# A change to a kernel

A Trainium2 kernel in Tile for eight cores. Each change is traced through the code before it is run; then its result is given, and at the end why.

## The inputs

From the reference program:

~~~python
D_MODEL = 1024
BATCH = 1
SEQ = 512
DEPTH = 1
DEC_BATCH = 1
DEC_SEQ = 1024
PAST_LEN = 128
GRID_W = 64
NA_HEADS = 8
NA_HEAD_DIM = D_MODEL // 16
NA_WIDTH = NA_HEADS * NA_HEAD_DIM
NA_KH_MAX = 8
NA_KW = 16
GLA_HEADS = 4
GLA_KEY_WIDTH = D_MODEL // 4
GLA_VAL_WIDTH = D_MODEL // 2
GLA_DK = GLA_KEY_WIDTH // GLA_HEADS
GLA_DV = GLA_VAL_WIDTH // GLA_HEADS
GLA_GATE_RANK = 16
GLA_GATE_NORMALIZER = 16.0
GLA_CHUNK = 16
D_FF = 4 * D_MODEL
RMS_EPS = 1e-6
IN_WIDTHS = (NA_WIDTH, NA_WIDTH, NA_WIDTH, GLA_KEY_WIDTH, GLA_KEY_WIDTH, GLA_VAL_WIDTH, GLA_VAL_WIDTH, GLA_GATE_RANK, GLA_GATE_RANK, D_MODEL, D_MODEL)
D_IN = sum(IN_WIDTHS)
kernel_name = 'hybrid_na_gla_encoder'
_first_inputs = setup_float32
_narrow_inputs = setup_float32
~~~

The reference program's inputs, by name, type and shape, before any split over the cores:

~~~text
x_prompt: bfloat16 [1, 512, 1024]
x_sample: bfloat16 [1, 1024, 1024]
norm_mix_g: bfloat16 [1, 1024]
w_in: bfloat16 [1, 1024, 5152]
b_in: bfloat16 [1, 5152]
na_rpb: bfloat16 [1, 8, 15, 31]
gk_fwd_w: bfloat16 [1, 16, 256]
gk_fwd_b: bfloat16 [1, 256]
gk_bwd_w: bfloat16 [1, 16, 256]
gk_bwd_b: bfloat16 [1, 256]
gla_norm_g: bfloat16 [1, 128]
w_br_na: bfloat16 [1, 512, 1024]
w_br_gla: bfloat16 [1, 512, 1024]
w_out: bfloat16 [1, 1024, 1024]
norm_mlp_g: bfloat16 [1, 1024]
w_up: bfloat16 [1, 1024, 4096]
w_down: bfloat16 [1, 4096, 1024]
norm_final_g: bfloat16 [1024]
~~~

## The kernel

This version passes the check below.

~~~python
import concourse.bass as bass
import concourse.tile as tile
from concourse import mybir
from concourse.masks import make_identity
BF = mybir.dt.bfloat16
F32 = mybir.dt.float32
ACT = mybir.ActivationFunctionType
OP = mybir.AluOpType
AX = mybir.AxisListType
EPS = 1e-6
NEG = -1.0e30
ALL = ("core_a", "core_b", "hbm")
def input_shard_spec():
    return {
        "x_prompt": (None, ALL, None),
        "x_sample": (None, ALL, None),
        "na_rpb": (None, ALL, None, None),
        "gk_fwd_w": (None, None, ("core_a", "core_b")),
        "gk_bwd_w": (None, None, ("core_a", "core_b")),
        "gk_fwd_b": (None, ("core_a", "core_b")),
        "gk_bwd_b": (None, ("core_a", "core_b")),
    }
class InOrder:
    def __init__(self, tc, eng):
        self.tc, self.eng = tc, eng
    def __getattr__(self, name):
        call = getattr(self.eng, name)
        def run(*a, **k):
            return self.tc.keep_in_program_order(call(*a, **k))
        return run
def kernel(tc, ins, outs):
    nc = tc.nc
    PE, DV, SC, GP, SY = nc.tensor, nc.vector, nc.scalar, nc.gpsimd, nc.sync
    groups = [list(range(8))]
    cst = tc.tile_pool(name="cst", bufs=1)
    wp = tc.tile_pool(name="wp", bufs=4)
    sb_cm = tc.tile_pool(name="sb", bufs=1)
    rot_cm = tc.tile_pool(name="rot", bufs=2)
    psp = tc.tile_pool(name="psp", bufs=1, space=bass.MemoryType.PSUM)
    dr = tc.tile_pool(name="dr", bufs=1, space=bass.MemoryType.DRAM)
    with cst as cst, wp as wp, psp as psp, dr as dr:
        sb = sb_cm.__enter__()
        rot = rot_cm.__enter__()
        def mmps():
            return psp.tile([128, 512], F32, name="mm", bufs=2)
        def tpps():
            return psp.tile([128, 1024], BF, name="tp", bufs=2)
        def atps():
            return psp.tile([128, 512], F32, name="at", bufs=4)
        V = rot.tile([128, 128], BF, name="P", tag="P", bufs=3)
        xs = rot.tile([128, 1024], BF, name="ee", bufs=5)
        xp = rot.tile([64, 1024], BF, name="ee", bufs=5)
        b = ins["b_in"]
        gw = cst.tile([32, 128], BF, name="gw")
        def rows(t):
            return t.rearrange("o (n w) -> (o n) w", w=128)
        V2 = rot.tile([128, 128], BF, name="P", tag="P", bufs=3)
        idn = cst.tile([128, 128], BF, name="idn")
        SC.preload_act_table_set("softplus")
        SY.dma_start(out=xs[:], in_=ins["x_sample"][0])
        SY.dma_start(out=xp[:], in_=ins["x_prompt"][0])
        GP.dma_start(out=V[0:8, :], in_=rows(ins["norm_mix_g"][0:1, :]))
        GP.dma_start(out=V[8:32, :], in_=rows(b[0:1, 0:3072]))
        make_identity(nc, idn[:])
        DV.memset(V2[32:64, :], 0.0)
        DV.memset(gw[:], 0.0)
        mhalf = cst.tile([128, 1], F32, name="mhalf")
        GP.memset(mhalf[:], -0.5)
        hist = []
        def wdma(out, in_):
            d = SY.dma_start(out=out, in_=in_)
            if len(hist) >= 3:
                tc.add_manual_dep(d.ins, hist[-3].ins.name, mybir.DependencyInfo(mybir.DependencyClass.Sync, mybir.DependencyReason.DATA), reason="pace")
            hist.append(d)
            if len(hist) >= 15:
                for _ in range(min(3, len(brs))):
                    rk, p, off, dr_ = brs.pop(0)
                    SY.dma_start(out=bia[rk][p * 16:(p + 1) * 16, :, off:off + 256],
                                 in_=bass.AP(t1.tensor, t1.offset + dr_ * 32, [[rl, 16], [480, 3], [1, 256]]))
        w_in = ins["w_in"][0]
        def load8(u, src, c0):
            for h_ in range(2):
                wdma(u[:, 4 * h_:4 * h_ + 4, :], src[512 * h_:512 * h_ + 512, c0:c0 + 512].rearrange("(k p) c -> p k c", p=128))
        def as4(u):
            return u.rearrange("p k c -> p (k c)").rearrange("p (k c) -> p k c", k=4)
        def load4(u, src):
            for h_ in range(2):
                wdma(as4(u)[:, 2 * h_:2 * h_ + 2, :], src[256 * h_:256 * h_ + 256, :].rearrange("(k p) c -> p k c", p=128))
        def wunit():
            return wp.tile([128, 2, 8, 512], BF, name="w")
        rl = 1440
        T1 = dr.tile([16, rl], BF, name="T1")
        ngt = rot.tile([16, rl], BF, name="fd", bufs=4)
        DV.memset(ngt[:], NEG)
        t1 = T1[:]
        rps = ins["na_rpb"][0, 0]
        def t1_put(c0, n, bk, off, cstep, idx, sstep):
            SY.dma_start(out=bass.AP(t1.tensor, t1.offset + c0 * rl + bk * 480 + off, [[32, 15], [rl + cstep, n], [1, 16]]),
                         in_=bass.AP(rps.tensor, rps.offset + idx, [[31, 15], [sstep, n], [1, 16]]))
        bia = [cst.tile([128, 3, 256 if i == 0 else 384], BF, name=f"bia{i}") for i in range(3)]
        DV.memset(bia[1][:], NEG)
        DV.memset(bia[2][:], NEG)
        ua, ub, uc = wunit(), wunit(), wunit()
        ulr = cst.tile([128, 8, 32], BF, name="ulr")
        SY.dma_start(out=ulr[:], in_=w_in[:, 3072:3104].rearrange("(k p) c -> p k c", p=128))
        load8(ua[:, 0], w_in, 1536)
        SY.dma_start(out=T1[:], in_=ngt[:])
        SY.dma_start(out=gw[0:16, 0:64], in_=ins["gk_fwd_w"][0])
        SY.dma_start(out=gw[16:32, 64:128], in_=ins["gk_bwd_w"][0])
        load8(ua[:, 1], w_in, 2048)
        t1_put(0, 8, 0, 0, 0, 15, -1)
        load8(ub[:, 0], w_in, 1024)
        t1_put(8, 8, 0, 0, 1, 7, 0)
        load8(ub[:, 1], w_in, 0)
        t1_put(0, 16, 1, 0, 1, 7, 0)
        load8(uc[:, 0], w_in, 512)
        t1_put(0, 8, 2, 8, 1, 7, 0)
        load8(uc[:, 1], w_in, 2560)
        t1_put(8, 8, 2, 16, 0, 7, -1)
        ug = []
        brs = []
        for r in range(8):
            brs.append((0, r, 0, 7 - r))
        for r in range(16):
            dr_, rs_ = (7 - r, 0) if r < 5 else ((3, r - 4) if r < 13 else (15 - r, 8))
            brs.append((1 + r // 8, r % 8, (rs_ - 4 * (r // 8)) * 32, dr_))
        for i in range(2):
            u = wunit()
            for j in range(2):
                load8(u[:, j], w_in, 3104 + 512 * i + 1024 * j)
            ug.append(u)
        ubr = wunit()
        for i, n in enumerate(("w_br_na", "w_br_gla")):
            load4(ubr[:, i], ins[n][0])
        uo = wunit()
        for i in range(2):
            load8(uo[:, i], ins["w_out"][0], 512 * i)
        uup = []
        for i in range(2):
            u = wunit()
            for j in range(2):
                load8(u[:, j], ins["w_up"][0], 1024 * i + 512 * j)
            uup.append(u)
        ones = cst.tile([128, 128], BF, name="ones")
        GP.memset(ones[:], 1.0)
        epsc = cst.tile([128, 1], F32, name="epsc")
        GP.memset(epsc[:], EPS)
        P1z = sb.tile([128, 12, 128], BF, name="P1z")
        P2z = sb.tile([128, 12, 128], BF, name="P2z")
        D1z = sb.tile([128, 12, 2, 128], BF, name="D1z")
        D2z = sb.tile([128, 12, 2, 128], BF, name="D2z")
        St = sb.tile([128, 12, 64], F32, name="St")
        Sfz = sb.tile([128, 12, 64], BF, name="Sfz")
        Sbz = sb.tile([128, 12, 64], BF, name="Sbz")
        DV.memset(P1z[:, :, 0:64], 0.0)
        DV.memset(P2z[:, :, 64:128], 0.0)
        DV.memset(Sfz[64:128], 0.0)
        def norm_tok(x, n):
            junk = rot.tile([128, 1024], BF, name="fd", bufs=4)
            ss = rot.tile([128, 1], F32, name="ss")
            SC.activation(out=junk[:n], in_=x[:], func=ACT.Square, accum_out=ss[:n])
            ms = rot.tile([128, 1], F32, name="ms")
            DV.tensor_scalar(out=ms[:n], in0=ss[:n], scalar1=1.0 / 1024, scalar2=EPS, op0=OP.mult, op1=OP.add)
            rs = rot.tile([128, 1], F32, name="rs")
            GP.tensor_tensor(out=rs[:n], in0=ms[:n], in1=mhalf[:n], op=OP.pow)
            un = rot.tile([128, 1024], BF, name="ee", bufs=5)
            DV.tensor_scalar(out=un[:n], in0=x[:], scalar1=rs[:n], scalar2=None, op0=OP.mult)
            return un
        uns = norm_tok(xs, 128)
        unp = norm_tok(xp, 64)
        GP.dma_start(out=V2[32:33, 0:32], in_=b[0:1, 3072:3104])
        GP.dma_start(out=V2[33:34, 0:64], in_=ins["gk_fwd_b"][0:1, :])
        GP.dma_start(out=V2[33:34, 64:128], in_=ins["gk_bwd_b"][0:1, :])
        GP.dma_start(out=V2[34:35, :], in_=ins["gla_norm_g"][0:1, :])
        GP.dma_start(out=V2[0:16, :], in_=rows(b[0:1, 3104:5152]))
        GP.dma_start(out=V2[16:24, :], in_=rows(ins["norm_mlp_g"][0:1, :]))
        GP.dma_start(out=V2[24:32, :], in_=ins["norm_final_g"].rearrange("(n w) -> n w", w=128))
        rmask = cst.tile([128, 4, 128], BF, name="rmask")
        DV.memset(rmask[:], 1.0)
        DV.memset(rmask[:, :, 0:1], 0.0)
        vps = tpps()
        PE.transpose(vps[:, 0:32], V[0:32, :], idn[0:32, 0:32])
        col = cst.tile([128, 96], F32, name="col")
        DV.tensor_copy(out=col[:, 0:32], in_=vps[:, 0:32])
        hb = cst.tile([128, 16], F32, name="hb")
        gn05 = cst.tile([128, 1], F32, name="gn05")
        ngkb = cst.tile([128, 1], F32, name="ngkb")
        uT = cst.tile([128, 8, 192], BF, name="uT")
        xT = cst.tile([128, 8, 192], BF, name="xT")
        def tok_to_feat(ts, tp_, evac):
            pvs = [tpps()[:].rearrange("p (k t) -> p k t", k=4) for _ in range(2)]
            for k in range(8):
                PE.transpose(pvs[k // 4][:, k % 4, 64:192], ts[:, k * 128:(k + 1) * 128], idn[:])
            for k in range(8):
                PE.transpose(pvs[k // 4][:, k % 4, 0:64], tp_[:64, k * 128:(k + 1) * 128], idn[:64, :64])
            for hf in range(2):
                evac(hf, pvs[hf])
        def ev_u(hf, pv):
            for k in range(4):
                kk = hf * 4 + k
                if k % 2 == 0:
                    DV.tensor_scalar(out=uT[:, kk, :], in0=pv[:, k, 0:192], scalar1=col[:, kk:kk + 1], scalar2=None, op0=OP.mult)
                else:
                    SC.activation(out=uT[:, kk, :], in_=pv[:, k, 0:192], func=ACT.Copy, scale=col[:, kk:kk + 1])
        def ev_x(hf, pv):
            SC.copy(out=xT[:, hf * 4:hf * 4 + 4, :], in_=pv[:, :, 0:192])
        tok_to_feat(uns, unp, ev_u)
        tok_to_feat(xs, xp, ev_x)
        vps = tpps()
        PE.transpose(vps[:, 0:64], V2[0:64, :], idn[0:64, 0:64])
        DV.tensor_copy(out=col[:, 32:96], in_=vps[:, 0:64])
        DV.tensor_scalar(out=hb[:], in0=col[:, 32:48], scalar1=0.5, scalar2=None, op0=OP.mult)
        DV.tensor_scalar(out=gn05[:], in0=col[:, 66:67], scalar1=0.5, scalar2=None, op0=OP.mult)
        DV.tensor_scalar(out=ngkb[:], in0=col[:, 65:66], scalar1=-1.0, scalar2=None, op0=OP.mult)
        alt = [0]
        def pjps():
            alt[0] += 1
            return (mmps if alt[0] % 2 else atps)()
        def proj(ps, lhs):
            for k in range(8):
                PE.matmul(ps, lhsT=lhs(k), rhs=uT[:, k, :], start=k == 0, stop=k == 7)
        sA = sb.tile([128, 8, 2, 192], BF, name="sA", tag="a6")
        sQ = sb.tile([128, 8, 192], BF, name="sQ", tag="sq")
        sL = sb.tile([32, 192], BF, name="sL")
        RA = sb.tile([128, 2, 1536], BF, name="RA")
        RQ = sb.tile([128, 1536], BF, name="RQ")
        RL = sb.tile([32, 1536], BF, name="RL", tag="rl")
        SEGS = ((0, 64, 0, 512), (64, 192, 512, 1536))
        pz = pjps()
        proj(pz[0:32, 0:192], lambda k: ulr[:, k, :])
        DV.tensor_scalar(out=sL[:], in0=pz[0:32, 0:192], scalar1=col[0:32, 64:65], scalar2=None, op0=OP.add)
        with tc.collective(replica_groups=groups, shared_outs=[RL[:]], sems=1) as cc:
            (r0,) = cc.sems
            n_ = 0
            for a0, a1, b0, b1 in SEGS:
                n_ += cc.remote_dma_broadcast_einops(RL[:, b0:b1].rearrange("p (r t) -> p r t", r=8), sL[:, a0:a1], remote_sem=r0, repeat="R p t -> S p R t")
            cc.wait_inc(r0, n_, acquire=[RL[:]])
        GP.memset(St[:], 0.0)
        GP.memset(Sbz[0:64], 0.0)
        for t in (D1z, D2z):
            GP.memset(t[:, :, 0, 64:128], 0.0)
            GP.memset(t[:, :, 1, 0:64], 0.0)
        def half_evac(eng, out, pz, a, bcol, scale):
            ap = pz[a * 64:a * 64 + 64, 0:192]
            bc_ = col[a * 64:a * 64 + 64, bcol:bcol + 1]
            if len(out.shape) == 3:
                ap = ap.unsqueeze(1).to_broadcast([64, out.shape[1], 192])
            if eng is SC and scale == 1.0:
                SC.activation(out=out, in_=ap, func=ACT.Identity, bias=bc_)
            else:
                eng.tensor_scalar(out=out, in0=ap, scalar1=bc_, scalar2=scale, op0=OP.add, op1=OP.mult)
        for j in range(4):
            pz = pjps()
            proj(pz[:, 0:192], lambda k: ua[:, 0, k, j * 128:(j + 1) * 128])
            for a in range(2):
                g = 2 * (j % 2) + a
                pr = slice(0, 64) if j < 2 else slice(64, 128)
                half_evac(DV if j < 2 else SC, sA[pr, 2 * g:2 * g + 2, 0, :], pz, a, 20 + j, 0.125 if j < 2 else 1.0)
        def proj_v(u, i):
            for j in range(4):
                pz = pjps()
                proj(pz[:, 0:192], lambda k: u[:, k, j * 128:(j + 1) * 128])
                for a in range(2):
                    half_evac((DV, SC)[a], sA[i * 64:i * 64 + 64, 2 * j + a, 1, :], pz, a, (16, 24)[i] + j, 1.0)
        proj_v(ua[:, 1], 1)
        def ftile():
            return rot.tile([128, 1536], F32, name="fd", bufs=4)
        def etile():
            return rot.tile([128, 1536], BF, name="ee", bufs=5)
        def v12(t):
            return t[:].rearrange("p (n t) -> p n t", t=128)
        def v24(t):
            return t[:].rearrange("p (n t) -> p n t", t=64)
        def bc(t, n):
            return t[:].unsqueeze(2).to_broadcast([128, t.shape[1], n])
        sp_ = ftile()
        for j in range(3):
            pz = atps()
            sl = slice(j * 512, (j + 1) * 512)
            PE.matmul(pz[:, :], lhsT=gw[:], rhs=RL[:, sl], start=True, stop=True)
            SC.activation(out=sp_[:, sl], in_=pz[:], func=ACT.Softplus, scale=-1.0, bias=ngkb[:])
        tc.keep_in_program_order(SC.preload_act_table_set("exp_and_others"))
        proj_v(ub[:, 0], 0)
        with tc.collective(replica_groups=groups, shared_outs=[RA[:]], sems=1) as cc:
            (r0,) = cc.sems
            n_ = 0
            for a0, a1, b0, b1 in SEGS:
                n_ += cc.remote_dma_broadcast_einops(RA[:, :, b0:b1].rearrange("p a (r t) -> p a r t", r=8), sA[:, :, :, a0:a1], remote_sem=r0, rearrange="R p S a t -> S p a R t")
            cc.wait_inc(r0, n_, acquire=[RA[:]])
        X = ftile()
        for j in range(3):
            sl = slice(j * 512, (j + 1) * 512)
            DV.tensor_tensor_scan(out=X[:, sl], data0=rmask[:].rearrange("p n t -> p (n t)"), data1=sp_[:, sl], initial=0.0, op0=OP.mult, op1=OP.add)
        bT = sb.tile([128, 12], F32, name="bT")
        bM = sb.tile([128, 12], F32, name="bM")
        bD = sb.tile([128, 24], F32, name="bD")
        dc = sb.tile([128, 12], F32, name="dc")
        GP.tensor_copy(out=bT[:], in_=v12(X)[:, :, 127])
        GP.tensor_copy(out=bM[:], in_=v12(X)[:, :, 63])
        GP.tensor_copy(out=bD[:], in_=v24(X)[:, :, 31])
        DV.tensor_tensor(out=X[64:128, :], in0=X[64:128, :], in1=sp_[64:128, :], op=OP.subtract)
        f2 = ftile()
        DV.tensor_tensor(out=v12(f2), in0=v12(X), in1=bc(bT, 128), op=OP.subtract)
        f = ftile()
        GP.tensor_tensor(out=v24(f), in0=v24(X), in1=bc(bD, 64), op=OP.subtract)
        for i in range(2):
            for j in range(4):
                pz = pjps()
                u = (ub[:, 1], uc[:, 0])[i]
                proj(pz[:, 0:192], lambda k: u[:, k, j * 128:(j + 1) * 128])
                for a in range(2):
                    half_evac((DV, SC)[i], sQ[i * 64:i * 64 + 64, 2 * j + a, :], pz, a, 8 + 4 * i + j, (0.125, 1.0)[i])
        with tc.collective(replica_groups=groups, shared_outs=[RQ[:]], sems=1) as cc:
            (r0,) = cc.sems
            n_ = 0
            for a0, a1, b0, b1 in SEGS:
                n_ += cc.remote_dma_broadcast_einops(RQ[:, b0:b1].rearrange("p (r t) -> p r t", r=8), sQ[:, :, a0:a1], remote_sem=r0, rearrange="R p S t -> S p R t")
            cc.wait_inc(r0, n_, acquire=[RQ[:]])
        trif = cst.tile([128, 128], BF, name="trif")
        trib = cst.tile([128, 128], BF, name="trib")
        GP.affine_select(out=trif[:], in_=ones[:], pattern=[[1, 128]], compare_op=OP.is_ge, fill=0.0, base=0, channel_multiplier=-1)
        GP.affine_select(out=trib[:], in_=ones[:], pattern=[[-1, 128]], compare_op=OP.is_ge, fill=0.0, base=0, channel_multiplier=1)
        PE, DV, SC = InOrder(tc, PE), InOrder(tc, DV), InOrder(tc, SC)
        sil = cst.tile([128, 4, 192], BF, name="sil")
        tg = cst.tile([128, 8, 2, 192], BF, name="tg")
        held = []
        def silu(g, gg, tt):
            DV.scalar_tensor_tensor(out=sil[:, g, :], in0=tt[:], scalar=1.0, in1=gg[:], op0=OP.add, op1=OP.mult)
        fc = [0]
        def gates():
            for g in range(4):
                fc[0] += 1
                pz = pjps() if fc[0] <= 12 else mmps()
                proj(pz[:, 0:192], lambda k: uc[:, 1, k, g * 128:(g + 1) * 128])
                gg = rot.tile([128, 192], F32, name="gg")
                DV.tensor_scalar(out=gg[:], in0=pz[:, 0:192], scalar1=col[:, 28 + g:29 + g], scalar2=None, op0=OP.add)
                tt = rot.tile([128, 192], BF, name="tt")
                SC.activation(out=tt[:], in_=gg[:], func=ACT.Tanh, scale=0.5)
                held.append((g, gg, tt))
                if len(held) > 1:
                    silu(*held.pop(0))
                yield
            silu(*held.pop(0))
            for i in range(2):
                for j in range(2):
                    for f in range(4):
                        fc[0] += 1
                        pz = pjps() if fc[0] <= 12 else mmps()
                        proj(pz[:, 0:192], lambda k: ug[i][:, j, k, f * 128:(f + 1) * 128])
                        ff = i * 4 + f
                        SC.activation(out=tg[:, ff, j, :], in_=pz[:, 0:192], func=ACT.Tanh, scale=0.5, bias=hb[:, j * 8 + ff:j * 8 + ff + 1])
                        yield
        QK1, vv = RA[:, 0], RA[:, 1]
        QK2 = sb.tile([128, 1536], BF, name="QK2", tag="q2")
        sB = sb.tile([64, 8, 192], BF, name="sB")
        RB = sb.tile([64, 8, 192], BF, name="RB")
        nao = cst.tile([128, 4, 192], BF, name="nao")
        glo = cst.tile([128, 4, 192], BF, name="glo")
        P1 = sb.tile([128, 1536], BF, name="P1", tag="rl")
        P2 = sb.tile([128, 1536], BF, name="P2")
        vT = sb.tile([128, 12, 64], BF, name="vT")
        kT = sb.tile([128, 12, 128], BF, name="kT")
        keep = {}
        def gla():
            fm = ftile()
            GP.tensor_tensor(out=v12(fm)[:, :, 0:64], in0=v12(X)[:, :, 0:64], in1=bc(bM, 64), op=OP.subtract)
            e1, e2, ed1, ed2, em = [etile() for _ in range(5)]
            q1v = QK1.rearrange("p (n t) -> p n t", t=128)
            def tr(src, dst, c0):
                for h0 in (0, 8):
                    n = min(8, 12 - h0)
                    ps = tpps()
                    pv = ps[:].rearrange("p (n t) -> p n t", t=128)
                    for j in range(n):
                        PE.transpose(pv[:, j, :], src[:, (h0 + j) * 128:(h0 + j + 1) * 128], idn[:])
                    SC.copy(out=dst[:, h0:h0 + n, :], in_=pv[:, 0:n, c0:c0 + 64])
            def dz(e, dst, src):
                for hf in range(2):
                    sl = slice(hf * 64, hf * 64 + 64)
                    DV.tensor_tensor(out=dst[:, :, hf, sl], in0=src[:, :, sl], in1=v12(e)[:, :, sl], op=OP.mult)
            def states(lo, L):
                ps = atps()
                pv = ps[:].rearrange("p (n t) -> p n t", t=64)
                for i in range(L - 1):
                    nf, nb_ = lo + i, lo + L - 1 - i
                    PE.matmul(pv[0:64, i, :], lhsT=kT[:, nf, 0:64], rhs=vT[:, nf, :], start=True, stop=True)
                    PE.matmul(pv[64:128, i, :], lhsT=kT[:, nb_, 64:128], rhs=vT[:, nb_, :], start=True, stop=True)
                DV.tensor_copy(out=St[:, lo + 1, :], in_=pv[:, 0, :])
                for i in range(1, L - 1):
                    DV.scalar_tensor_tensor(out=St[:, lo + i + 1, :], in0=St[:, lo + i, :], scalar=dc[:, lo + i:lo + i + 1], in1=pv[:, i, :], op0=OP.mult, op1=OP.add)
            SC.activation(out=e1[:], in_=X[:], func=ACT.Exp, scale=-1.0 / 16)
            DV.tensor_tensor(out=v12(fm)[:, :, 64:128], in0=bc(bM, 64), in1=v12(X)[:, :, 64:128], op=OP.subtract)
            SC.activation(out=e2[:], in_=f2[:], func=ACT.Exp, scale=1.0 / 16)
            yield
            DV.tensor_scalar(out=f[:], in0=f[:], scalar1=640.0, scalar2=-640.0, op0=OP.min, op1=OP.max)
            DV.tensor_copy(out=dc[0:64, :], in_=bT[0:64, :])
            for lo, L in ((0, 4), (4, 8)):
                DV.tensor_copy(out=dc[64:128, lo:lo + L], in_=bT[64:128, lo:lo + L][:, ::-1])
            DV.tensor_copy(out=QK2[0:64, :], in_=QK1[64:128, :])
            DV.tensor_copy(out=QK2[64:128, :], in_=QK1[0:64, :])
            SC.activation(out=ed1[:], in_=f[:], func=ACT.Exp, scale=-1.0 / 16)
            yield
            DV.tensor_tensor(out=P1[:], in0=QK1, in1=e1[:], op=OP.mult)
            SC.activation(out=ed2[:], in_=f[:], func=ACT.Exp, scale=1.0 / 16)
            tr(vv, vT[:], 64)
            yield
            DV.tensor_tensor(out=P2[:], in0=QK2[:], in1=e2[:], op=OP.mult)
            tr(P1[:], kT[:, :, 64:128], 64)
            yield
            dz(ed1, D1z, q1v)
            SC.activation(out=em[:], in_=fm[:], func=ACT.Exp, scale=1.0 / 16)
            SC.activation(out=dc[:], in_=dc[:], func=ACT.Exp, scale=-1.0 / 16)
            tr(P2[:], kT[:, :, 0:64], 0)
            yield
            dz(ed2, D2z, v12(QK2))
            yield
            states(0, 4)
            DV.tensor_tensor(out=P1z[:, :, 64:128], in0=q1v[:, :, 64:128], in1=v12(em)[:, :, 64:128], op=OP.mult)
            DV.tensor_tensor(out=P2z[:, :, 0:64], in0=v12(QK2)[:, :, 0:64], in1=v12(em)[:, :, 0:64], op=OP.mult)
            yield
            states(4, 8)
            yield
            def scores(g):
                pf, pb = atps(), atps()
                for j in range(4):
                    n = g * 4 + j
                    fv, bv = pf[:, j * 128:(j + 1) * 128], pb[:, j * 128:(j + 1) * 128]
                    for hf in range(2):
                        sl = slice(hf * 64, hf * 64 + 64)
                        PE.matmul(fv[:, sl], lhsT=D2z[0:64, n, hf, :], rhs=D1z[0:64, n, hf, sl], start=True, stop=hf == 0)
                        if hf == 1:
                            PE.matmul(fv[:, sl], lhsT=P2z[0:64, n, :], rhs=P1z[0:64, n, sl], start=False, stop=True)
                    for hf in range(2):
                        sl = slice(hf * 64, hf * 64 + 64)
                        PE.matmul(bv[:, sl], lhsT=D1z[64:128, n, hf, :], rhs=D2z[64:128, n, hf, sl], start=True, stop=hf == 1)
                        if hf == 0:
                            PE.matmul(bv[:, sl], lhsT=P1z[64:128, n, :], rhs=P2z[64:128, n, sl], start=False, stop=True)
                af = rot.tile([128, 4, 128], BF, name="af")
                ab = rot.tile([128, 4, 128], BF, name="ab")
                DV.tensor_tensor(out=af[:], in0=pf[:].rearrange("p (n t) -> p n t", t=128), in1=trif[:].unsqueeze(1).to_broadcast([128, 4, 128]), op=OP.mult)
                DV.tensor_tensor(out=ab[:], in0=pb[:].rearrange("p (n t) -> p n t", t=128), in1=trib[:].unsqueeze(1).to_broadcast([128, 4, 128]), op=OP.mult)
                return af, ab
            def outp(g, af, ab, sG):
                po = mmps()
                lo, L = (0, 4) if g == 0 else (4, 8)
                for j in range(4):
                    n = g * 4 + j
                    i = n - lo
                    ov = po[0:64, j * 128:(j + 1) * 128]
                    cs = slice(n * 128, (n + 1) * 128)
                    todo = [(vT[:, n, :], af[:, j, :]), (vT[:, n, :], ab[:, j, :])]
                    if i > 0:
                        todo.append((Sfz[:, n, :], P1[:, cs]))
                    if i < L - 1:
                        todo.append((Sbz[:, lo + L - 1 - i, :], P2[:, cs]))
                    for m, (l_, r_) in enumerate(todo):
                        PE.matmul(ov, lhsT=l_, rhs=r_, start=m == 0, stop=m == len(todo) - 1)
                if g == 0:
                    SC.copy(out=sG[:, :, 0:64], in_=po[0:64, :].rearrange("p (r t) -> p r t", r=8))
                else:
                    SC.copy(out=sG[:, (g - 1) * 4:g * 4, 64:192], in_=po[0:64, :].rearrange("p (r t) -> p r t", r=4))
            sG = sb.tile([64, 8, 192], BF, name="sG", tag="a6")
            sqg = keep["sqg"] = rot.tile([128, 4, 192], BF, name="ee", bufs=5)
            RG = sb.tile([64, 8, 192], BF, name="RG", tag="q2")
            a0 = scores(0)
            yield
            SC.copy(out=Sfz[0:64, :, :], in_=St[0:64, :, :])
            SC.copy(out=Sbz[64:128, :, :], in_=St[64:128, :, :])
            a1 = scores(1)
            yield
            outp(0, *a0, sG)
            a2 = scores(2)
            yield
            outp(1, *a1, sG)
            yield
            outp(2, *a2, sG)
            with tc.collective(replica_groups=groups, shared_outs=[RG[:]], sems=1) as cc:
                (r0,) = cc.sems
                n1 = cc.remote_dma_broadcast_einops(RG[:], sG[:], remote_sem=r0, rearrange="R p S f -> S p R f")
                cc.wait_inc(r0, n1, acquire=[RG[:]])
            yield
            RGv = RG[:].rearrange("p (j two) t -> p j two t", two=2)
            for hf in range(2):
                DV.tensor_copy(out=glo[hf * 64:hf * 64 + 64], in_=RGv[:, :, hf, :])
            DV.tensor_tensor(out=sqg[:], in0=glo[:], in1=glo[:], op=OP.mult)
            yield
        def gla_norm():
            sqg = keep["sqg"]
            ps = atps()
            for h in range(4):
                PE.matmul(ps[:, h:h + 1], lhsT=sqg[:, h, 64:192], rhs=ones[:, 0:1], start=True, stop=True)
            for h in range(4):
                PE.matmul(ps[0:64, 4 + h:5 + h], lhsT=sqg[:, h, 0:64], rhs=ones[:, 0:1], start=True, stop=True)
            mg_ = rot.tile([128, 8], F32, name="mg_", bufs=1)
            DV.memset(mg_[64:128, 4:8], 1.0)
            DV.tensor_scalar(out=mg_[:, 0:4], in0=ps[:, 0:4], scalar1=1.0 / 128, scalar2=EPS, op0=OP.mult, op1=OP.add)
            DV.tensor_scalar(out=mg_[0:64, 4:8], in0=ps[0:64, 4:8], scalar1=1.0 / 128, scalar2=EPS, op0=OP.mult, op1=OP.add)
            rg = rot.tile([128, 8], BF, name="rg", bufs=1)
            GP.tensor_tensor(out=rg[:], in0=mg_[:], in1=mhalf[:].to_broadcast([128, 8]), op=OP.pow)
            DV.tensor_tensor(out=glo[:], in0=glo[:], in1=sil[:], op=OP.mult)
            yield
            for hf in range(2):
                ps = atps()
                pv = ps[:, 0:384].rearrange("p (a t) -> p a t", a=2)
                for a in range(2):
                    h = 2 * hf + a
                    PE.matmul(pv[:, a, 64:192], lhsT=rg[:, h:h + 1].to_broadcast([128, 128]), rhs=idn[:], start=True, stop=True)
                for a in range(2):
                    h = 2 * hf + a
                    PE.matmul(pv[:, a, 0:64], lhsT=rg[0:64, 4 + h:5 + h].to_broadcast([64, 128]), rhs=idn[0:64, 0:64], start=True, stop=True)
                gv = glo[:, 2 * hf:2 * hf + 2, :]
                DV.scalar_tensor_tensor(out=gv, in0=gv, scalar=gn05[:], in1=pv, op0=OP.mult, op1=OP.mult)
            yield
        nqB = sb.tile([128, 12, 128], BF, name="nqB")
        GP.memset(nqB[0:64], 0.0)
        vW = sb.tile([128, 4, 24 * 32], BF, name="vW", tag="a6")
        W0 = (0, 8, 24, 32)
        vn = sb.tile([128, 25 * 64], BF, name="vn")
        GP.memset(vn[:, 24 * 64:], 0.0)
        nkp = RQ[:, 0:512].rearrange("p (r c) -> p r c", c=64)
        nks = RQ[:, 512:1536].rearrange("p (r c) -> p r c", c=64)
        def na():
            vvr = vv.rearrange("p (r c) -> p r c", c=64)
            for w in range(4):
                GP.tensor_copy(out=vW[:, w].rearrange("p (r c) -> p r c", c=32), in_=vvr[:, :, W0[w]:W0[w] + 32])
            for i in range(3):
                DV.tensor_copy(out=nqB[64:128, 4 * i:4 * i + 4, :].rearrange("p w (r c) -> p r w c", c=16),
                               in_=RQ[0:64, 512 * i:512 * i + 512].rearrange("p (r w c) -> p r w c", w=4, c=16))
            yield
            for w in range(4):
                ps = tpps()
                pv = ps[:, 0:768].rearrange("p (n t) -> p n t", t=128)
                for gi in range(6):
                    PE.transpose(pv[:, gi, :], vW[:, w, gi * 128:(gi + 1) * 128], idn[:])
                DV.tensor_copy(out=vn[:, w * 384:w * 384 + 384].rearrange("p (n t) -> p n t", t=64), in_=pv[:, :, 0:64])
                yield
            def s1(bk_):
                rk, w = bk_ // 4, bk_ % 4
                bk = (0, 1, 1, 2)[w]
                ng = 2 if rk == 0 else 3
                nkey = ng * 128
                ks = slice(W0[w], W0[w] + 32)
                kvw = nkp[:, :, ks] if rk == 0 else nks[:, (rk - 1) * 4:(rk - 1) * 4 + 12, ks]
                sp = atps()
                PE.matmul(sp[:, 0:nkey], lhsT=nqB[:, rk * 4 + w, :], rhs=kvw, start=True, stop=False)
                PE.matmul(sp[:, 0:nkey], lhsT=idn[:], rhs=bia[rk][:, bk, :], start=False, stop=True)
                mx = rot.tile([128, 1], F32, name="mx", bufs=4)
                DV.tensor_reduce(out=mx[:], in_=sp[:, 0:nkey], axis=AX.X, op=OP.max, negate=True)
                P = rot.tile([128, 384], BF, name="P", bufs=3)
                sm = rot.tile([128, 1], F32, name="sm", bufs=4)
                SC.activation(out=P[:, 0:nkey], in_=sp[:, 0:nkey], func=ACT.Exp, bias=mx[:], accum_out=sm[:])
                return P, sm
            def s2(bk_, P, sm):
                nkey = 256 if bk_ < 4 else 384
                rc = rot.tile([128, 1], F32, name="rc", bufs=4)
                DV.reciprocal(out=rc[:], in_=sm[:])
                DV.tensor_scalar(out=P[:, 0:nkey], in0=P[:, 0:nkey], scalar1=rc[:], scalar2=None, op0=OP.mult)
            def s3(bk_, P):
                ng = 2 if bk_ < 4 else 3
                pt = tpps()
                for j in range(ng):
                    PE.transpose(pt[:, j * 128:(j + 1) * 128], P[:, j * 128:(j + 1) * 128], idn[:])
                PT = rot.tile([128, 384], BF, name="PT", bufs=2)
                DV.tensor_copy(out=PT[:, 0:ng * 128], in_=pt[:, 0:ng * 128])
                return PT
            def s4(bk_, PT):
                rk, w = bk_ // 4, bk_ % 4
                ng = 2 if rk == 0 else 3
                g0 = (0, 2, 3)[rk]
                po = mmps()
                for j in range(ng):
                    PE.matmul(po[:, 0:128], lhsT=vn[:, (w * 6 + g0 + j) * 64:(w * 6 + g0 + j) * 64 + 128], rhs=PT[:, j * 128:(j + 1) * 128], start=j == 0, stop=j == ng - 1)
                if rk == 0:
                    SC.copy(out=sB[0:64, :, 16 * w:16 * w + 16], in_=po[0:64, 0:128].rearrange("p (r c) -> p r c", c=16))
                else:
                    s0 = (rk - 1) * 4
                    for par in range(2):
                        a = 64 + par * 64 + 16 * w
                        SC.copy(out=sB[0:64, s0:s0 + 4, a:a + 16],
                                in_=po[0:64, 0:128].rearrange("p (s two c) -> p s two c", two=2, c=16)[:, :, par, :])
            st = {}
            for t in range(15):
                if t < 12:
                    st[t] = s1(t)
                if 2 <= t < 14:
                    st[t - 2] = s3(t - 2, st[t - 2][0])
                if 1 <= t < 13:
                    s2(t - 1, *st[t - 1])
                if t >= 3:
                    s4(t - 3, st[t - 3])
                yield
        streams = {"g": gla(), "n": na(), "f": gates(), "r": gla_norm()}
        def play(order):
            for c in order:
                next(streams[c], 0)
        play("gf" "gff" "gff" "gff" "gff" "ngf" "nf" "gf" "nng" "nf" "gng" "nf" "gngn" "nf" "gngn" "nnf" "nnnnnn")
        with tc.collective(replica_groups=groups, shared_outs=[RB[:]], sems=1) as cc:
            (r0,) = cc.sems
            n1 = cc.remote_dma_broadcast_einops(RB[:], sB[:], remote_sem=r0, rearrange="R p S f -> S p R f")
            cc.wait_inc(r0, n1, acquire=[RB[:]])
        play("rfrf" "r")
        for c in "gnfr":
            for _ in streams[c]:
                pass
        PE, DV, SC = nc.tensor, nc.vector, nc.scalar
        RBv = RB[:].rearrange("p (j two) t -> p j two t", two=2)
        for hf in range(2):
            DV.tensor_copy(out=nao[hf * 64:hf * 64 + 64], in_=RBv[:, :, hf, :])
        rot_cm.__exit__(None, None, None)
        sb_cm.__exit__(None, None, None)
        sb_cm = tc.tile_pool(name="sb2", bufs=1, reuse_waits="tile")
        rot_cm = tc.tile_pool(name="rot2", bufs=2, reuse_waits="tile")
        sb = sb_cm.__enter__()
        rot = rot_cm.__enter__()
        cnt = [0]
        def wnext():
            cnt[0] += 1
            if cnt[0] <= 4:
                return sb.tile([128, 2, 8, 512], BF, name=f"w2_{cnt[0]}")
            return wunit()
        for i in range(2, 4):
            u = wnext()
            for j in range(2):
                load8(u[:, j], ins["w_up"][0], 1024 * i + 512 * j)
            uup.append(u)
        udn = []
        for i in range(4):
            u = wnext()
            for j in range(2):
                load4(u[:, j], ins["w_down"][0, (2 * i + j) * 512:(2 * i + j + 1) * 512, :])
            udn.append(u)
        mg = sb.tile([128, 8, 192], BF, name="mg")
        ubv = [ubr[:, i].rearrange("p k c -> p (k c)").rearrange("p (k c) -> p k c", k=4) for i in range(2)]
        for f_ in range(8):
            ps = pjps()
            for i, src in enumerate((nao, glo)):
                for k in range(4):
                    PE.matmul(ps[:, i * 192:(i + 1) * 192], lhsT=ubv[i][:, k, f_ * 128:(f_ + 1) * 128], rhs=src[:, k, :], start=k == 0, stop=k == 3)
            mt = rot.tile([128, 2, 192], BF, name="mt")
            DV.scalar_tensor_tensor(out=mt[:], in0=tg[:, f_], scalar=1.0, in1=ps[:, 0:384].rearrange("p (a t) -> p a t", a=2), op0=OP.add, op1=OP.mult)
            DV.tensor_tensor(out=mg[:, f_, :], in0=mt[:, 0, :], in1=mt[:, 1, :], op=OP.add)
        h1 = sb.tile([128, 8, 192], F32, name="h1")
        u2 = sb.tile([128, 8, 192], BF, name="u2")
        psn = psp.tile([128, 512], F32, name="tp", bufs=2)
        for f_ in range(8):
            ps = pjps()
            for k in range(8):
                PE.matmul(ps[:, 0:192], lhsT=uo[:, f_ // 4, k, (f_ % 4) * 128:(f_ % 4 + 1) * 128], rhs=mg[:, k, :], start=k == 0, stop=k == 7)
            DV.scalar_tensor_tensor(out=h1[:, f_, :], in0=ps[:, 0:192], scalar=0.5, in1=xT[:, f_, :], op0=OP.mult, op1=OP.add)
            sq = rot.tile([128, 192], BF, name="sq")
            SC.activation(out=sq[:], in_=h1[:, f_, :], func=ACT.Square)
            DV.tensor_scalar(out=u2[:, f_, :], in0=h1[:, f_, :], scalar1=col[:, 48 + f_:49 + f_], scalar2=None, op0=OP.mult)
            PE.matmul(psn[:, 0:192], lhsT=ones[:], rhs=sq[:], start=f_ == 0, stop=f_ == 7)
        rn2 = sb.tile([128, 192], F32, name="rn2")
        DV.tensor_scalar(out=rn2[:], in0=psn[:, 0:192], scalar1=1.0 / 1024, scalar2=EPS, op0=OP.mult, op1=OP.add)
        DV.reciprocal(out=rn2[:], in_=rn2[:])
        hd = sb.tile([128, 32, 192], BF, name="hd")
        for f_ in range(32):
            ps = pjps()
            u = uup[f_ // 8]
            for k in range(8):
                PE.matmul(ps[:, 0:192], lhsT=u[:, (f_ // 4) % 2, k, (f_ % 4) * 128:(f_ % 4 + 1) * 128], rhs=u2[:, k, :], start=k == 0, stop=k == 7)
            rl_ = rot.tile([128, 192], BF, name="rl_")
            SC.activation(out=rl_[:], in_=ps[:, 0:192], func=ACT.Relu)
            DV.tensor_tensor(out=hd[:, f_, :], in0=rl_[:], in1=rl_[:], op=OP.mult)
        pts, ptp = tpps(), tpps()
        pss, psq = atps(), atps()
        udv = [[u[:, j].rearrange("p k c -> p (k c)").rearrange("p (k c) -> p k c", k=4) for j in range(2)] for u in udn]
        for f_ in range(8):
            ps = pjps()
            for k in range(32):
                PE.matmul(ps[:, 0:192], lhsT=udv[k // 8][(k // 4) % 2][:, k % 4, f_ * 128:(f_ + 1) * 128], rhs=hd[:, k, :], start=k == 0, stop=k == 31)
            h2 = rot.tile([128, 192], F32, name="h2")
            DV.tensor_tensor(out=h2[:], in0=ps[:, 0:192], in1=rn2[:], op=OP.mult)
            GP.tensor_tensor(out=h2[:], in0=h2[:], in1=h1[:, f_, :], op=OP.add)
            sq = rot.tile([128, 192], BF, name="sq")
            SC.activation(out=sq[:], in_=h2[:], func=ACT.Square)
            hg = rot.tile([128, 192], BF, name="hg")
            DV.tensor_scalar(out=hg[:], in0=h2[:], scalar1=col[:, 56 + f_:57 + f_], scalar2=None, op0=OP.mult)
            PE.matmul(pss[:, 0:1], lhsT=sq[:, 64:192], rhs=ones[:, 0:1], start=f_ == 0, stop=f_ == 7)
            PE.matmul(psq[0:64, 0:1], lhsT=sq[:, 0:64], rhs=ones[:, 0:1], start=f_ == 0, stop=f_ == 7)
            PE.transpose(pts[:, f_ * 128:(f_ + 1) * 128], hg[:, 64:192], idn[:])
            PE.transpose(ptp[0:64, f_ * 128:(f_ + 1) * 128], hg[:, 0:64], idn[:])
        Os = sb.tile([128, 1024], BF, name="Os")
        Op = sb.tile([64, 1024], BF, name="Op")
        rf = sb.tile([128, 2], F32, name="rf")
        rf2 = sb.tile([128, 2], F32, name="rf2")
        for n, j, pt, O, pq in ((128, 0, pts, Os, pss), (64, 1, ptp, Op, psq)):
            DV.tensor_scalar(out=rf[:n, j:j + 1], in0=pq[:n, 0:1], scalar1=1.0 / 1024, scalar2=EPS, op0=OP.mult, op1=OP.add)
            GP.tensor_tensor(out=rf2[:n, j:j + 1], in0=rf[:n, j:j + 1], in1=mhalf[:n], op=OP.pow)
            DV.tensor_scalar(out=O[:, 0:512], in0=pt[:n, 0:512], scalar1=rf2[:n, j:j + 1], scalar2=None, op0=OP.mult)
            SC.activation(out=O[:, 512:1024], in_=pt[:n, 512:1024], func=ACT.Copy, scale=rf2[:n, j:j + 1])
        Es = wp.tile([128, 8, 1024], BF, name="w")
        Ep = wp.tile([64, 8, 1024], BF, name="w")
        with tc.collective(replica_groups=groups, shared_outs=[Es[:], Ep[:]], sems=2) as cc:
            ra, rb = cc.sems
            n1 = cc.remote_dma_broadcast_einops(Es[:], Os[:], remote_sem=ra, repeat="R p f -> S p R f")
            n2 = cc.remote_dma_broadcast_einops(Ep[:], Op[:], remote_sem=rb, repeat="R p f -> S p R f")
            cc.wait_inc(ra, n1, acquire=[Es[:]])
            cc.wait_inc(rb, n2, acquire=[Ep[:]])
        for r in range(8):
            SY.dma_start(out=outs[1][0, r * 128:(r + 1) * 128, :], in_=Es[:, r, :])
        SY.dma_start(out=outs[0][0].rearrange("(r t) d -> t r d", t=64), in_=Ep[:])
        rot_cm.__exit__(None, None, None)
        sb_cm.__exit__(None, None, None)
~~~

## The check

Each version is built for the chip and then run in the instruction-level simulator with its race detector on. The run must end, and the outputs must be finite and agree with the reference within bounds. A version can fail by a data race, a semaphore race, a deadlock, NaN or inf, wrong values, a read of memory that it has not written, or a refusal by the build. The simulator fills memory that was never written with NaN and refuses most reads of bytes that still belong to an earlier tile. Tile gives a tile its slot at its first write; tiles of one tag take their slots in the order in which the code first writes them, while other ready work may be reordered; a deadlock over slots is found when the kernel is built.

## Change 1, to the kernel above

~~~diff
--- before.py
+++ after.py
@@ -337,10 +337,11 @@
                 tt = rot.tile([128, 192], BF, name="tt")
                 SC.activation(out=tt[:], in_=gg[:], func=ACT.Tanh, scale=0.5)
                 held.append((g, gg, tt))
-                if len(held) > 1:
+                if len(held) > 2:
                     silu(*held.pop(0))
                 yield
-            silu(*held.pop(0))
+            while held:
+                silu(*held.pop(0))
             for i in range(2):
                 for j in range(2):
                     for f in range(4):
@@ -362,8 +363,10 @@
         kT = sb.tile([128, 12, 128], BF, name="kT")
         keep = {}
         def gla():
+            GP.tensor_scalar(out=f[:], in0=f[:], scalar1=640.0, scalar2=-640.0, op0=OP.min, op1=OP.max)
             fm = ftile()
             GP.tensor_tensor(out=v12(fm)[:, :, 0:64], in0=v12(X)[:, :, 0:64], in1=bc(bM, 64), op=OP.subtract)
+            GP.tensor_tensor(out=v12(fm)[:, :, 64:128], in0=bc(bM, 64), in1=v12(X)[:, :, 64:128], op=OP.subtract)
             e1, e2, ed1, ed2, em = [etile() for _ in range(5)]
             q1v = QK1.rearrange("p (n t) -> p n t", t=128)
             def tr(src, dst, c0):
@@ -389,35 +392,32 @@
                 for i in range(1, L - 1):
                     DV.scalar_tensor_tensor(out=St[:, lo + i + 1, :], in0=St[:, lo + i, :], scalar=dc[:, lo + i:lo + i + 1], in1=pv[:, i, :], op0=OP.mult, op1=OP.add)
             SC.activation(out=e1[:], in_=X[:], func=ACT.Exp, scale=-1.0 / 16)
-            DV.tensor_tensor(out=v12(fm)[:, :, 64:128], in0=bc(bM, 64), in1=v12(X)[:, :, 64:128], op=OP.subtract)
             SC.activation(out=e2[:], in_=f2[:], func=ACT.Exp, scale=1.0 / 16)
             yield
-            DV.tensor_scalar(out=f[:], in0=f[:], scalar1=640.0, scalar2=-640.0, op0=OP.min, op1=OP.max)
+            DV.tensor_tensor(out=P1[:], in0=QK1, in1=e1[:], op=OP.mult)
+            tr(vv, vT[:], 64)
+            yield
+            tr(P1[:], kT[:, :, 64:128], 64)
+            SC.activation(out=ed1[:], in_=f[:], func=ACT.Exp, scale=-1.0 / 16)
+            DV.tensor_copy(out=QK2[0:64, :], in_=QK1[64:128, :])
+            DV.tensor_copy(out=QK2[64:128, :], in_=QK1[0:64, :])
+            DV.tensor_tensor(out=P2[:], in0=QK2[:], in1=e2[:], op=OP.mult)
             DV.tensor_copy(out=dc[0:64, :], in_=bT[0:64, :])
             for lo, L in ((0, 4), (4, 8)):
                 DV.tensor_copy(out=dc[64:128, lo:lo + L], in_=bT[64:128, lo:lo + L][:, ::-1])
-            DV.tensor_copy(out=QK2[0:64, :], in_=QK1[64:128, :])
-            DV.tensor_copy(out=QK2[64:128, :], in_=QK1[0:64, :])
-            SC.activation(out=ed1[:], in_=f[:], func=ACT.Exp, scale=-1.0 / 16)
-            yield
-            DV.tensor_tensor(out=P1[:], in0=QK1, in1=e1[:], op=OP.mult)
+            yield
+            tr(P2[:], kT[:, :, 0:64], 0)
+            SC.activation(out=dc[:], in_=dc[:], func=ACT.Exp, scale=-1.0 / 16)
             SC.activation(out=ed2[:], in_=f[:], func=ACT.Exp, scale=1.0 / 16)
-            tr(vv, vT[:], 64)
-            yield
-            DV.tensor_tensor(out=P2[:], in0=QK2[:], in1=e2[:], op=OP.mult)
-            tr(P1[:], kT[:, :, 64:128], 64)
-            yield
             dz(ed1, D1z, q1v)
+            yield
             SC.activation(out=em[:], in_=fm[:], func=ACT.Exp, scale=1.0 / 16)
-            SC.activation(out=dc[:], in_=dc[:], func=ACT.Exp, scale=-1.0 / 16)
-            tr(P2[:], kT[:, :, 0:64], 0)
-            yield
             dz(ed2, D2z, v12(QK2))
             yield
             states(0, 4)
+            yield
             DV.tensor_tensor(out=P1z[:, :, 64:128], in0=q1v[:, :, 64:128], in1=v12(em)[:, :, 64:128], op=OP.mult)
             DV.tensor_tensor(out=P2z[:, :, 0:64], in0=v12(QK2)[:, :, 0:64], in1=v12(em)[:, :, 0:64], op=OP.mult)
-            yield
             states(4, 8)
             yield
             def scores(g):
@@ -593,7 +593,7 @@
         def play(order):
             for c in order:
                 next(streams[c], 0)
-        play("gf" "gff" "gff" "gff" "gff" "ngf" "nf" "gf" "nng" "nf" "gng" "nf" "gngn" "nf" "gngn" "nnf" "nnnnnn")
+        play("gf" "gf" "gf" "gf" "gf" "nf" "gnnf" "gnnf" "gnf" "gnf" "gnf" "gnf" "gnf" "nf" "nf" "nnf" "nnn" "nngn")
         with tc.collective(replica_groups=groups, shared_outs=[RB[:]], sems=1) as cc:
             (r0,) = cc.sems
             n1 = cc.remote_dma_broadcast_einops(RB[:], sB[:], remote_sem=r0, rearrange="R p S f -> S p R f")
~~~

### Trace

1. The hunks in order.
 - `gates()`: the `held` threshold goes from 1 to 2, and the tail becomes a `while held` loop. This touches tags `gg` and `tt` in `rot`, and `sil`.
 - Top of `gla()`: the clamp of `f` and the second half of `fm` move to GP.
 - Body of `gla()`: P1, vT, kT, QK2, P2, dc, ed1, ed2, em, dz and states are reordered, with one yield fewer.
 - `play`: a new interleaving string.

2. Hunk 1, slots. `rot_cm = tc.tile_pool(name="rot", bufs=2)`, and `gg = rot.tile([128, 192], F32, name="gg")` and `tt = rot.tile([128, 192], BF, name="tt")` give no `bufs`. Each tag therefore has two slots. How many tiles are live when a third is first written?
 - g=0: `DV.tensor_scalar(out=gg[:]...)` takes slot 0, SC Tanh writes tt0, held has 1 entry, no silu.
 - g=1: gg1 and tt1 take slot 1, held has 2 entries; 2 > 2 is false, no silu.
 - g=2: `DV.tensor_scalar(out=gg[:]...)` makes the first write of gg2. Both slots hold gg0 and gg1. The reader that frees gg0, `silu(0)`, is traced only after `held.append` of the third entry makes 3 > 2.
 In the earlier code silu(0) was traced at g=1, before gg2.

3. Could the scheduler hoist silu(0) ahead of the write of gg2? silu(0) needs only gg0 and tt0, so as ready work it might be. But `silu` uses `DV.scalar_tensor_tensor`, and `PE, DV, SC = InOrder(tc, PE), InOrder(tc, DV), InOrder(tc, SC)` runs before `gates` is played; the rebinding to `nc.vector` comes only after all streams are drained. `InOrder.run` returns `self.tc.keep_in_program_order(call(*a, **k))`. Both the gg2 write and silu(0) are DV instructions under this pin, with the gg2 write first. So the write of gg2 waits for the release of gg0, the release waits for silu(0), and silu(0) waits behind the write of gg2 on DV. That is a closed cycle.

4. Does another reader or engine open it? gg0 is read by SC Tanh and by silu(0); a release depends on all accessors, so Tanh finishing is not enough. `tt` has the same shape: tt2 needs tt0 freed by silu(0), though gg2 blocks first. Is g=2 reached? `play` gives f in "gf" "gf" "gf", so the third f step arrives before any drain. The cycle depends on no timing.

5. GP moves. `GP.tensor_scalar` on `f` and `GP.tensor_tensor` into `fm` use only SBUF tiles (f, X, bM), so the rule that GpSimd cannot access PSUM is respected. The writer of f is the earlier GP subtract from X and bD; same-partition work, and Tile tracks the dependency. The `fd` tag has four slots: sp_, X, f2, f are live, and fm needs the slot of sp_, whose last read, `in1=sp_[64:128, :]`, is traced well before. The clamp now precedes both reads of f by ed1 and ed2. This place closes.

6. Body of `gla()`. P1 is written from e1 before `tr(P1...)`; QK2 is copied before P2 and before `dz(ed2...)`; dc is filled before its Exp, and that Exp is before states. em is written before P1z, and both P1z and P2z before `scores`. vT and kT, both halves, precede `states(0, 4)`. The `ee` tag has five slots and is first written e1, e2, ed1, ed2, em, as many as the slots; sqg follows once e1 is done. No missing writer.

7. `play` counts. gla now has 13 yields: seven through `states(4, 8)`, then six. The string gives g 5+2+5+1 = 13, so the RG collective is traced. n gets 1+4+5+2+2+3+3 = 20 against 1+4+15 = 20 yields, so sB is complete before RB. f gets 16 of 20; silu(0..3) are all traced by the fifth f, well before `gla_norm` reads sil. sG (tag `a6`) is first written at `outp(0, ...)`, the tenth g step, after the vW transposes of the first five n steps. These counts hold.

8. Weighing: the data flow of the reordering closes, but two slots for `gg` against three held tiles, with DV pinned, gives a cycle on every schedule. Forecast: the build finds a deadlock over slots at the write of gg for g=2.

Verdict before the run: it deadlocks (chance of passing: 3 in 100).

### Result

The version deadlocked.

~~~text
concourse.bass_interp.DeadlockException: Deadlock detected!
Tile gg_711 (needed by I-712, InstTensorScalarPtr from kernel.py::29) is waiting for a slot of tag 'gg' (without tag= or offset=, a tile's tag is its name) of pool 'rot' (bufs=2); all of that tag's slots are held by gg_645, gg_675.
Tile RG_870 (needed by I-1108, InstRemoteDMABroadcastHostgenTriggerAnt from kernel.py::477) is waiting for a slot of tag 'q2' of pool 'sb' (bufs=1); all of that tag's slots are held by QK2_611.
Tile w_207 (needed by I-208, InstDMACopy from kernel.py::71) is waiting for a slot of tag 'w' (without tag= or offset=, a tile's tag is its name) of pool 'wp' (bufs=4); all of that tag's slots are held by w_163, w_174, w_191, w_202.
If the tiles on a line above must be live at the same time, raise bufs= for their tag or give some of them another tag.
Core 0, ins I-211, InstDMACopy from kernel.py::71 deadlocked waiting for instruction I-208, InstDMACopy from kernel.py::71 to complete in instruction I-211
Core 0, ins I-213, InstDMACopy from kernel.py::71 deadlocked waiting for instruction I-209, InstDMACopy from kernel.py::71 to complete in instruction I-213
Core 0, ins I-714, InstActivation from kernel.py::29 deadlocked waiting for instruction I-712, InstTensorScalarPtr from kernels/til
~~~

## Trying a fix

Steps 2 to 4 found this fault: gg_711, first written by I-712, is the third `gg` tile, gg_645 and gg_675 are the first two, and bufs=2 is the tag's count. A repair can trace `silu` of the oldest pair before that write. A third slot would strain a nearly full SBUF.

~~~diff
--- before.py
+++ after.py
@@ -333,4 +333,6 @@
                 pz = pjps() if fc[0] <= 12 else mmps()
                 proj(pz[:, 0:192], lambda k: uc[:, 1, k, g * 128:(g + 1) * 128])
+                if len(held) > 1:
+                    silu(*held.pop(0))
                 gg = rot.tile([128, 192], F32, name="gg")
                 DV.tensor_scalar(out=gg[:], in0=pz[:, 0:192], scalar1=col[:, 28 + g:29 + g], scalar2=None, op0=OP.add)
@@ -338,6 +340,4 @@
                 SC.activation(out=tt[:], in_=gg[:], func=ACT.Tanh, scale=0.5)
                 held.append((g, gg, tt))
-                if len(held) > 2:
-                    silu(*held.pop(0))
                 yield
             while held:
~~~

At g=2 the first pair is read by `silu` before the third pair is written, and at g=3 the second; the tail drains the last two, so two slots of `gg` and `tt` suffice. No bytes are added. The waits on RG and w_207 likely follow from the stalled streams. The remaining risk is a second fault hidden behind the first, in the reordered `gla()` or the new `play` string; their counts and slots close on recount. Chance of passing: 88 in 100.

The patched version passed the check.

The run confirms that two slots of `gg` and `tt` suffice once `silu` of the oldest pair is traced before the next write, and that no second fault was hidden; the patched version was not run on a chip. The patch cures the fault. It gives up part of the delay: `silu(0)` now comes before the `gg` write of g=2, not after. A third slot for `gg` was not run.

## Why change 1 failed

Deciding rule, from `keep_in_program_order` in `InOrder.run` and the two slots that `bufs=2` gives: a pinned queue cannot free a slot with an instruction placed behind the one that waits for it. Before the change `if len(held) > 1:` protected these lines, since `silu(0)` was traced at g=1, ahead of the third `gg`. The other two slot waits are likely follow-on waits, as the run without this cycle passes.

On a chip. The build stops while the instructions are being ordered, so no program exists and nothing reaches a chip.

The trace in hindsight. Steps 2 and 3 decided it: three held tiles against two slots, with DV pinned. The message names the same order of tiles. Step 4's claim that gg2 blocks first fits too, as the printed part has no line for `tt`. Recounted: 13 g, 20 n and 16 f steps, seven plus six yields in `gla()`. The pass of the patched version settles for this check the doubts that steps 5 to 7 closed, on the GP clamp, the reordered body and the play string, since the patch moves only the pop in `gates()`. The trace named no second fault.

To carry over. When a change delays the consumer of a rotating tile, count the tiles held at each new first write against the tag's `bufs`, and check whether `keep_in_program_order` puts the freeing read behind that write on the same engine.
